# A change to a kernel

A Trainium2 kernel in Tile. Each change is traced through the code before it is run; then its result is given, and at the end why.

## The inputs

From the reference program:

~~~python
D_MODEL = 1024
BATCH = 1
SEQ = 256
DEPTH = 2
N_MIXERS = 2
ROPE_THETA = 500000.0
ROT_DIM = 16
Q_BLOCK = 128
NORM_EPS = 1e-6
NEG_INF = -1e30
DA_HEAD_DIM = 64
DA_V_DIM = 2 * DA_HEAD_DIM
DA_HEADS = D_MODEL // DA_V_DIM
NSA_HEAD_DIM = 64
NSA_HEADS = D_MODEL // NSA_HEAD_DIM
NSA_KV_GROUPS = 2
NSA_HEADS_PER_GROUP = NSA_HEADS // NSA_KV_GROUPS
NSA_CMP_BLOCK = 32
NSA_CMP_STRIDE = 16
NSA_CMP_HIDDEN = 4 * NSA_HEAD_DIM
NSA_SEL_BLOCK = 64
NSA_TOP_N = 16
NSA_WINDOW = 512
NSA_FORCE = 1e4
NSA_IN_DIM = NSA_HEADS * NSA_HEAD_DIM + 6 * NSA_KV_GROUPS * NSA_HEAD_DIM + 3 * NSA_HEADS
MOE_GROUPS = 4
MOE_EXPERTS_PER_GROUP = 8
MOE_EXPERTS = MOE_GROUPS * MOE_EXPERTS_PER_GROUP
MOE_TOP_K = 2
MOE_HIDDEN = D_MODEL // 4
N_MEM = 256
MLSTM_HEADS = 4
MLSTM_HEAD_DIM = D_MODEL // 16
MLSTM_WIDTH = MLSTM_HEADS * MLSTM_HEAD_DIM
MLSTM_CHUNK = 64
MLSTM_CONV = 4
CONF_CHANNELS = D_MODEL // 4
CONF_KERNEL = 31
FOX_HEADS = 8
FOX_HEAD_DIM = D_MODEL // 16
FOX_BLOCK = 128
def setup_inputs(seed=0):
    out = dict(first_inputs(seed))
    for name, value in second_inputs(seed + 1).items():
        if name != "x":
            out[name + "_2"] = value
    return out
def setup_inputs(seed=0):
    import zlib
    import numpy as np
    out = dict(_drawn_inputs(seed))
    spreads = {}
    factors = {'nsa_cmp_pos': 4.171,
     'nsa_cmp_b1': 8.0,
     'moe_b_group': 4.867,
     'moe_b_expert': 2.715,
     'mlstm_conv_b_2': 3.1,
     'mlstm_b_i_2': 64.0,
     'conf_ln_w_2': 3.873,
     'conf_ln_b_2': 2.941,
     'norm_xattn_w_2': 4.175,
     'norm_mem_w_2': 3.564,
     'norm_final_w_2': 8.416,
     'norm_ffn_w_2': 3.726}
    for name, (base, spread) in spreads.items():
        noise = np.random.default_rng([zlib.crc32(name.encode()), seed]).standard_normal(out[name].shape)
        drawn = base * np.exp(spread * noise) if base else spread * noise
        out[name] = __import__('jax').numpy.asarray(drawn.astype(out[name].dtype))
    for name, factor in factors.items():
        out[name] = (out[name] * factor).astype(out[name].dtype)
    return out
~~~

## The kernel

This version passes the check below. Parts that the changes do not touch are left out, as marked.

~~~python
import math
from contextlib import ExitStack
import concourse.bass as bass
import concourse.tile as tile
from concourse import mybir
from concourse.bass import ds
import concourse._compat as _compat
def _warn_once_fixed(msg, *args, **kwargs):
    kwargs.pop("level", None)
_compat.warn_once_per_call_stack = _warn_once_fixed
_compat.log.warn_once_per_call_stack = _warn_once_fixed
try:
    import concourse.bass as _b
    _b.log.warn_once_per_call_stack = _warn_once_fixed
except Exception:
    pass
F32 = mybir.dt.float32
F32R = mybir.dt.float32r
BF = mybir.dt.bfloat16
I32 = mybir.dt.int32
U32 = mybir.dt.uint32
AF = mybir.ActivationFunctionType
OP = mybir.AluOpType
AX = mybir.AxisListType
PSUM = bass.MemoryType.PSUM
# ... lines 26 to 33 stand in the diff
def interleave(*gens):
    gens = [g for g in gens if g is not None]
    while gens:
        for g in list(gens):
            try:
                next(g)
            except StopIteration:
                gens.remove(g)
def drain(g):
    if g is not None:
        for _ in g:
            pass
class Filler:
    def __init__(self, *items):
        self.items = list(items)
    def step(self, n=1):
        while n and self.items:
            try:
                next(self.items[0])
                n -= 1
            except StopIteration:
                self.items.pop(0)
    def need(self, done):
        while not done():
            assert self.items
            self.step()
    def drain(self):
        self.step(1 << 30)
class Kernel:
    def __init__(self, ctx, tc, A, out):
        self.ctx, self.tc, self.nc, self.A, self.out = ctx, tc, tc.nc, A, out
    def pool(self, name, bufs=1, psum=False, ctx=None):
        kw = {"space": PSUM} if psum else {}
        return (ctx or self.ctx).enter_context(self.tc.tile_pool(name=name, bufs=bufs, **kw))
    def get(self, a, b, srcs, key=None, keep=False):
        if key is not None and key in self.ready:
            return self.ready.pop(key)
        pool = self.wpool
        if self.more and not keep:
            pool = pool if self.nget % (NBUF + self.more[1]) < NBUF else self.more[0]
            self.nget += 1
        t = pool.tile([128, 2048], F32, name="w", tag="w")
        v = t[:, :a * b].rearrange("p (a b) -> p a b", b=b)
        for sl, src in srcs:
            self.nc.sync.dma_start(v if sl is None else sl(v), src)
        return v
    def ahead(self, key, a, b, srcs):
        self.ready[key] = self.get(a, b, srcs)
    def widen(self, ctx, n):
        self.more, self.nget = (self.pool("wmore", n, ctx=ctx), n), 0
        ctx.callback(self.narrow)
    def narrow(self):
        self.more = None
    def cols(self, w, c0, n):
        return self.get(8, n, [(None, w.rearrange("(p j) n -> p j n", j=8)[:, :, c0:c0 + n])])
    def rows(self, w, c, n=2):
        return self.get(n, w.shape[1], [(None, w[c * 128:(c + n) * 128, :].rearrange("(j p) n -> p j n", p=128))])
    def pieces(self, specs):
        for key, a, b, srcs, perm in specs:
            src = self.get(a, b, srcs, key=key)
            h = max(1, 1024 // b)
            for i in range(0, a, h):
                hi = self.split_p.tile([128, h, b], F32R, name="whi", tag="whi")
                lo = self.split_p.tile([128, h, b], F32R, name="wlo", tag="wlo")
                s = src[:, i:i + h, :]
                eng = self.nc.gpsimd if self.on_pool(self.npiece) else self.nc.vector
                self.npiece += 1
                if perm:
                    for c in range(2):
                        pv = lambda z: z.rearrange("p j (c h d) -> p j c h d", c=2, h=2)[:, :, c]
                        sv = s.rearrange("p j (h c d) -> p j h c d", c=2, h=2)[:, :, :, c]
                        self.nc.scalar.activation(pv(hi), sv, AF.Copy)
                        eng.tensor_tensor(out=pv(lo), in0=sv, in1=pv(hi).bitcast(F32), op=OP.subtract)
                else:
                    self.nc.scalar.activation(hi, s, AF.Copy)
                    f = lambda z: z.rearrange("p a b -> p (a b)")
                    fl, fs, fh = f(lo), f(s), f(hi).bitcast(F32)
                    m = h * b if eng is self.nc.gpsimd else self.share * h * b // 1024
                    if m:
                        self.nc.gpsimd.tensor_tensor(out=fl[:, h * b - m:], in0=fs[:, h * b - m:],
# ... lines 114 to 118 left out
    def feed(self, ctx, specs, bufs=3, on_pool=lambda i: i < 3, share=0):
        self.split_p = self.pool("split", bufs, ctx=ctx)
        self.gen, self.sp, self.depth = self.pieces(specs), [], bufs
        self.on_pool, self.npiece, self.share = on_pool, 0, share
        self.prime()
# ... lines 124 to 146 left out
    def setup(self):
        nc, A = self.nc, self.A
        self.ready, self.ada_done, self.more = {}, set(), None
        self.wpool = self.pool("wpool", NBUF)
# ... lines 151 to 185 left out
        self.before = c.tile([128, 128], BF, name="before")
        V.tensor_scalar(self.before, jp, 0.0, None, op0=OP.is_gt)
# ... lines 188 to 343 left out
        for tag, bufs in tags:
# ... lines 345 to 469 left out
    def causal_softmax(self, s, pool, bufs=2):
# ... lines 471 to 485 left out
    def transposed(self, ps, pool, a0, a1, bufs=2):
# ... lines 487 to 494 left out
    def diff(self, g1):
# ... lines 496 to 502 left out
        with ExitStack() as ph:
            specs = []
            for u in range(4):
                specs += [self.cspec(("q", u), w_in, u * 256), self.cspec(("k", u), w_in, 1024 + u * 256),
                          self.cspec(("v", u), w_in, 2048 + u * 256)]
            specs += [self.rspec(("o", c // 2), w_out, c) for c in range(0, 8, 2)]
            psA, ada = self.psA, self.ada_fill
            P = self.pool("diff", ctx=ph)
            oT = self.alloc_hl(P, [128, 8, 256], "oT")
            on = {}
            with ExitStack() as ph1:
# ... lines 514 to 519 left out
                self.feed(ph, specs)
# ... lines 521 to 600 left out
                    o = P.tile([128, 4, 128], F32, name="on", tag="on", bufs=2)
# ... lines 602 to 720 left out
        slot = P.tile([128, 2, n], F32, name="slot")
        V.scalar_tensor_tensor(slot, rk, 1.0, sel, op0=OP.add, op1=OP.mult)
        V.tensor_scalar(slot, slot, -1.0, None, op0=OP.add)
        over = P.tile([128, 2, n], F32, name="over")
        V.tensor_scalar(over, slot, float(cap), None, op0=OP.is_ge)
# ... lines 726 to 769 left out
    def general(self, ov, n, scale, shift, combo, wg, wu, wd, ff, gate):
        nc, V, tc = self.nc, self.nc.vector, self.tc
        nch = ff // 256
        with ExitStack() as ph:
            P = self.pool("gen", ctx=ph)
            ps = self.pool("genps", psum=True, ctx=ph)
# ... lines 776 to 812 left out
    def moe(self, l, g2, late=None):
# ... lines 814 to 822 left out
        with ExitStack() as ph:
            self.widen(ph, NMORE)
            P = self.pool("moe", ctx=ph)
# ... lines 826 to 829 left out
            with ExitStack() as ph1:
# ... lines 831 to 865 left out
                for a in [a for p in range(3) for a in pair_loads(p)][:NBUF + NMORE]:
# ... lines 867 to 869 left out
            ps = self.pool("moeps2", psum=True, ctx=ph)
            P = self.pool("moe2", ctx=ph)
# ... lines 872 to 991 left out
    def nsa(self, g1):
# ... lines 993 to 1004 left out
        with ExitStack() as ph:
            self.feed(ph, [self.cspec("kc", w_in, 1024), two("ks", 1280, 1536), two("vs", 1408, 1664),
# ... lines 1007 to 1011 left out
            ps = self.pool("nsaps", psum=True, ctx=ph)
            P = self.pool("nsa", ctx=ph)
            P1 = self.pool("nsa1", 2, ctx=ph)
# ... lines 1015 to 1213 left out
            PB = self.pool("nsaB", ctx=ph)
# ... lines 1215 to 1332 left out
    def xattn(self, l):
        nc, V, A = self.nc, self.nc.vector, self.A
        w_q, w_o = A["xattn_w_q_2"][l], A["xattn_w_o_2"][l]
        with ExitStack() as ph:
            self.feed(ph, [self.cspec(("q", u), w_q, u * 256) for u in range(2)]
                      + [self.rspec(("o", c // 2), w_o, c) for c in range(0, 4, 2)])
            P = self.pool("xat", 2, ctx=ph)
            hT = self.alloc_hl(P, [128, 8, 256], "hT")
            oT = self.alloc_hl(P, [128, 4, 256], "oT")
            ps = self.pool("xatps", psum=True, ctx=ph)
# ... lines 1343 to 1345 left out
            self.norm_T(bk, hT, self.nxT[:, l])
            Q, S, AT = {}, {}, {}
            def proj(u):
                p = mm()
                yield from self.features(("q", u), p, hT)
                q = P.tile([128, 2, 256], F32, name="q")
                nc.scalar.activation(q, p, AF.Copy)
                for c in range(2):
                    Q[2 * u + c] = q[:, c]
                yield
            def att(h):
                s = ps.tile([128, 2, 256], F32, name="s", tag="s", bufs=2)
                for qt in range(2):
                    nc.tensor.matmul(s[:, qt], Q[h][:, qt * 128:(qt + 1) * 128], self.mk[:, h], start=True, stop=True)
                p = P.tile([128, 2, 256], F32, name="p")
                nmx = self.tmp.tile([128, 2], F32, name="nmx", tag="nmx", bufs=4)
                sm = self.tmp.tile([128, 2], F32, name="sm", tag="sm", bufs=4)
                self.softmax_parts(s, 2, 256, p, nmx, sm, scale=128 ** -0.5)
                rs = self.tmp.tile([128, 2], F32, name="rs", tag="rs", bufs=4)
                V.reciprocal(rs, sm)
                for qt in range(2):
                    V.tensor_scalar(p[:, qt], p[:, qt], rs[:, qt:qt + 1], None, op0=OP.mult)
                S[h] = p
            def tr(h):
                p = S.pop(h)
                pt = ps.tile([128, 2, 256], F32, name="pt", tag="pt", bufs=2)
                for mt in range(2):
                    for qt in range(2):
                        nc.tensor.transpose(pt[:, mt, qt * 128:(qt + 1) * 128], p[:, qt, mt * 128:(mt + 1) * 128],
                                            self.ident)
                AT[h] = P.tile([128, 2, 256], F32, name="pT")
                nc.scalar.activation(AT[h], pt, AF.Copy)
            def pv(h):
                pT = AT.pop(h)
                po = ps.tile([128, 256], F32, name="po", tag="po", bufs=1)
                for mt in range(2):
                    nc.tensor.matmul(po, self.mv[:, mt, h * 128:(h + 1) * 128], pT[:, mt], start=mt == 0, stop=mt == 1)
                self.split_act(oT[0][:, h], oT[1][:, h], po)
            if l == 0:
                self.mem_first()
            fill = Filler(proj(0), proj(1), *([self.mem_prep(1, lambda: mm().rearrange("p a b -> p (a b)"))]
                                              if l == 0 else []))
            for n in range(6):
                if n < 4:
                    fill.need(lambda: n in Q)
                    att(n)
                fill.step(1 + n // 2)
                if n >= 2:
                    pv(n - 2)
                fill.step(n // 2)
                if 1 <= n <= 4:
                    tr(n - 1)
                if n == 4:
                    acc = [[mm().rearrange("p a b -> p (a b)") for _ in range(2)],
                           [ps.tile([128, 512], F32, name="acc", tag="s", bufs=2) for _ in range(2)]]
                    o = self.out_proj("o", 4, oT, acc)
                if n >= 4:
                    next(o)
            drain(o)
            if l == 0:
                kv = self.mem_kv(1, 0, lambda: next(self.banks(ps, ("pt", 2))))
                for _ in range(4):
                    next(kv)
                self.add_x(acc)
                drain(kv)
                return
            self.route_prep(8, self.nffnT[:, 1], None, None)
            xT = P.tile([128, 2, 8, 128], F32, name="xT", bufs=1)
            bk = self.banks(ps, ("pt", 2), ("pt", 2), ("mm", 3), ("mm", 3))
            pl = ps.tile([128, 512], F32, name="pl", tag="po", bufs=1)
            self.add_x(acc, after=self.route_rows(8, xT, bk, pl))
            self.route_logits(8, xT, False)
    def ffn(self):
        nc, V, A = self.nc, self.nc.vector, self.A
        wg, wu, wd = A["ffn_w_gate_2"][0], A["ffn_w_up_2"][0], A["ffn_w_down_2"][0]
        n = wg.shape[1] // 256
        with ExitStack() as ph:
            specs = []
            for i in range(n + 1):
                if i < n:
# ... lines 1426 to 1432 stand in the diff
            self.norm_T(self.banks(ps, *[(f"acc{t}{h}", 1) for t in range(2) for h in range(2)], *[("gu", 4)] * 4),
                        hT, self.nffnT[:, 0])
            acc = [[ps.tile([128, 512], F32, name=f"acc{t}{h}") for h in range(2)] for t in range(2)]
            AT = {}
            def down(i):
                aT = AT.pop(i)
                w = [self.piece(("d", i))[0] for _ in range(2)]
                for t in range(2):
                    for h in range(2):
                        for q in range(2):
                            self.mm3(acc[t][h], tuple(z[:, q, t * 128:(t + 1) * 128] for z in aT),
                                     tuple(z[:, h * 512:(h + 1) * 512] for z in w[q]), i + q == 0,
                                     i == n - 1 and q == 1)
            for i in range(n):
                pp = []
                for nm in "gu":
                    p = ps.tile([128, 2, 256], F32, name="pgu", tag="gu", bufs=4)
                    drain(self.features((nm, i), p, hT))
                    pp.append(p)
                sg = P.tile([128, 2, 256], F32, name="sg")
                nc.scalar.activation(sg, pp[0], AF.Silu)
                V.tensor_tensor(out=sg, in0=pp[1], in1=sg, op=OP.mult)
                AT[i] = (P.tile([128, 2, 256], F32R, name="ah"), P.tile([128, 2, 256], F32R, name="al"))
                self.split_act(AT[i][0], AT[i][1], sg)
                if i >= 1:
                    down(i - 1)
            down(n - 1)
            kv = self.mem_kv(1, 1, lambda: next(self.banks(ps, ("gu", 4))))
            for _ in range(4):
                next(kv)
            self.add_x(acc)
            drain(kv)
    def add_u(self, s, h, start):
        w = self.ident[:, h:h + 1].to_broadcast([128, 128])
        for qt in range(2):
            self.nc.tensor.matmul(s[:, 128 * qt:128 + 256 * qt], w, self.uT[:, :128 * (qt + 1)],
                                  start=start and qt == 0, stop=False, skip_group_check=True)
    def mixer_load(self, l):
        nc, A, r0, c0 = self.nc, self.A, 0, 0
        for key, n in (("mlstm_conv_w_2", 16), ("mlstm_conv_b_2", 4), ("conf_conv_w_2", 62), ("conf_conv_b_2", 2),
                       ("conf_ln_w_2", 2), ("conf_ln_b_2", 2), ("mlstm_norm_w_2", 2)):
            src = A[key][l]
            pat = "(c p) -> c p" if len(src.shape) == 1 else "k (c p) -> (k c) p"
            nc.gpsimd.dma_start(self.mrows[r0:r0 + n], src.rearrange(pat, p=128))
            r0 += n
        for key, n in (("mlstm_b_i_2", 4), ("mlstm_b_f_2", 4), ("fox_b_f_2", 8)):
            b = A[key]
            nc.gpsimd.dma_start(self.mbias[:, c0:c0 + n],
                                bass.AP(tensor=b.tensor, offset=b.offset + l * n, ap=[[0, 128], [1, n]]))
            c0 += n
    def mixer(self, l, first=None):
        nc, V, A = self.nc, self.nc.vector, self.A
        w_in, w_out = A["w_in_2"][l], A["w_out_2"][l]
        w_in3 = w_in.rearrange("(p j) n -> p j n", j=8)
        with ExitStack() as ph:
            specs = [self.cspec(("glu", i), w_in, 1032 + i * 256) for i in (1, 0)]
            specs.append(("gates", 8, 128, [(lambda z: z[:, :, 0:64], w_in3[:, :, 968:1032]),
                                            (lambda z: z[:, :, 64:128], w_in3[:, :, 3024:3088])], False))
            specs += [self.cspec(("qk", i), w_in, i * 256) for i in range(2)]
            specs += [self.cspec(("mvo", i), w_in, 512 + i * 256) for i in range(2)]
            for i in range(2):
                specs += [self.cspec(("fq", i, k), w_in, 1544 + 512 * k + 256 * i) for k in range(2)]
# ... lines 1495 to 1501 stand in the diff
            hT = self.alloc_hl(P, [128, 8, 256], "hT")
            cv = P.tile([128, 90], F32, name="cv")
            rows, bias = self.mrows, self.mbias
            def mm():
                return ps.tile([128, 2, 256], F32, name="mm", tag="mm", bufs=3)
            def bank():
                return mm().rearrange("p a b -> p (a b)")
            def scores():
                return ps.tile([128, 2, 512], F32, name="s", tag="s", bufs=1)
            def col(base, stride=1):
                return lambda c, k=0: cv[:, base + stride * k + c:base + stride * k + c + 1]
            mcw, mcb, ccw = col(0, 4), col(16), col(20, 2)
            ccb, lnw, lnb, mnw = col(82), col(84), col(86), col(88)
            uT = self.uT = P.tile([128, 256], F32, name="uT")
            eM = P.tile([128, 2, 4], F32, name="eM")
            Wm = P.tile([128, 4, 384], F32, name="Wm")
            mqk = P.tile([128, 4, 256], F32, name="mqk")
            mvo, fv = (g.rearrange("p (t n) -> p t n", t=2) for g in self.gb)
            u = P.tile([128, 2, 286], F32, name="u")
            hc = P.tile([128, 2, 256], F32, name="hc")
            num = P.tile([128, 2, 4, 64], F32, name="num")
            den = P.tile([128, 2, 4], F32, name="den")
            D = set()
            if l == 0:
                for _ in self.banks(ps, ("pt", 2), ("pt", 2), ("s", 1)):
                    pass
                drain(self.mem_prep(0, bank))
                first()
# ... lines 1530 to 1536 stand in the diff
                drain(kv)
            def glu():
                V.memset(u[:, :, 0:30], 0.0)
                for i in (1, 0):
                    p = mm()
                    yield from self.features(("glu", i), p, hT)
                    if i == 1:
                        nc.scalar.activation(u[:, :, 30:286], p, AF.Sigmoid)
                        yield
                V.tensor_tensor(out=u[:, :, 30:286], in0=p, in1=u[:, :, 30:286], op=OP.mult)
            def conv_glu():
                for q in range(2):
                    V.tensor_scalar(hc[:, q], u[:, q, 0:256], ccw(q, 0), ccb(q), op0=OP.mult, op1=OP.add)
                for k in range(1, 31):
                    for q in range(2):
                        V.scalar_tensor_tensor(hc[:, q], u[:, q, k:k + 256], ccw(q, k), hc[:, q], op0=OP.mult,
                                               op1=OP.add)
                    if k % 2 == 0:
                        yield
            def gates():
                p = mm()
                drain(self.features("gates", p, hT, n=1))
                gT = P.tile([128, 256], F32, name="gT")
                nc.scalar.activation(gT, p[:, 0], AF.Copy)
                yield
                p = mm()
                for t in range(2):
                    nc.tensor.transpose(p[:, t, 0:128], gT[:, t * 128:(t + 1) * 128], self.ident)
                G = P.tile([128, 2, 16], F32, name="G")
                for i in range(2):
                    V.tensor_tensor(out=G[:, :, 8 * i:8 * i + 8], in0=p[:, :, 56 + 64 * i:64 + 64 * i],
                                    in1=bias[:, None, 8 * i:8 * i + 8].to_broadcast([128, 2, 8]), op=OP.add)
                f = G[:, :, 4:16]
                nl = P.tile([128, 2, 12], F32, name="nl")
                e = P.tile([128, 2, 12], F32, name="ge")
                V.tensor_scalar(nl, f, -1.0, None, op0=OP.mult)
                V.tensor_tensor(out=e, in0=nl, in1=f, op=OP.max)
                nc.scalar.activation(e, e, AF.Exp, scale=-1.0)
                nc.scalar.activation(e, e, AF.Ln, bias=1.0)
                V.scalar_tensor_tensor(nl, nl, 0.0, e, op0=OP.max, op1=OP.add)
                ip = P.tile([128, 2, 12], F32, name="ip")
                V.memset(ip, 0.0)
                V.tensor_copy(ip[:, :, 0:4], G[:, :, 0:4])
                V.memset(uT, 0.0)
                yield
                yield
                p = mm()
                pu = p[0:12, 0]
                nc.tensor.matmul(pu, nl[:, 0], self.tri, start=True, stop=False)
                nc.tensor.matmul(pu[:, 128:256], nl[:, 1], self.tri[:, 0:128], start=False, stop=False)
                for t in range(2):
                    nc.tensor.matmul(pu[:, t * 128:(t + 1) * 128], ip[:, t], self.ident, start=False, stop=t == 1)
                V.tensor_copy(uT[0:12], pu)
                pc = mm()
                nc.tensor.matmul(pc[:, 0, 0:4], self.tri[:, 0:128], nl[:, 0, 0:4], start=True, stop=True)
                nc.tensor.matmul(pc[:, 1, 0:4], self.ones, nl[:, 0, 0:4], start=True, stop=False)
                nc.tensor.matmul(pc[:, 1, 0:4], self.tri[:, 0:128], nl[:, 1, 0:4], start=False, stop=True)
                nM = P.tile([128, 2, 4], F32, name="nM")
                V.tensor_copy(eM, pc[:, :, 0:4])
                yield
                for a in range(2):
                    s = scores()
                    for i in range(2):
                        self.add_u(s[:, i], 2 * a + i, True)
                        self.add_mask(s[:, i])
                    for qt in range(2):
                        sq = s[:, :, 128 * qt:128 + 256 * qt]
                        m = nM[:, qt, 2 * a:2 * a + 2]
                        V.tensor_reduce(m, sq, axis=AX.X, op=OP.max)
                        V.tensor_scalar(m, m, 0.0, -1.0, op0=OP.max, op1=OP.mult)
                        for i in range(2):
                            nc.scalar.activation(Wm[:, 2 * a + i, 128 * qt:128 + 256 * qt], sq[:, i], AF.Exp,
                                                 bias=m[:, i:i + 1])
                    yield
                V.tensor_tensor(out=eM, in0=eM, in1=nM, op=OP.add)
                nc.scalar.activation(eM, eM, AF.Exp)
            def conv_qk():
                for i in range(2):
                    p = mm()
                    yield from self.features(("qk", i), p, hT)
# ... lines 1617 to 1725 left out
                p = mm()
                for c in range(2):
                    for t in range(2):
                        nc.tensor.transpose(p[:, t, c * 128:(c + 1) * 128], hc[:, c, t * 128:(t + 1) * 128], self.ident)
                st = P.tile([128, 2, 6], F32, name="cst")
                ag = P.tile([128, 2, 2], F32, name="cag")
                for t in range(2):
                    V.bn_stats(st[:, t], p[:, t])
                    V.bn_aggr(ag[:, t], st[:, t])
                rs = P.tile([128, 2], F32, name="crs")
                V.tensor_scalar(rs, ag[:, :, 1], 1e-6, None, op0=OP.add)
                r = self.tmp.tile([128, 16], F32, name="rstd", tag="rstd")[:, 0:2]
                self.rsqrt(r, rs)
                cr = P.tile([128, 2, 256], F32, name="cr", tag="raw")
                for t in range(2):
                    V.tensor_scalar(cr[:, t], p[:, t], ag[:, t, 0:1], r[:, t:t + 1], op0=OP.subtract, op1=OP.mult)
                yield
                p = mm()
                for c in range(2):
                    for t in range(2):
                        nc.tensor.transpose(p[:, c, t * 128:(t + 1) * 128], cr[:, t, c * 128:(c + 1) * 128], self.ident)
                d = P.tile([128, 2, 256], F32, name="cd", tag="raw")
                for c in range(2):
                    nc.scalar.activation(d[:, c], p[:, c], AF.Silu, scale=lnw(c), bias=lnb(c))
                self.split_act(cat[0][:, 2:4], cat[1][:, 2:4], d)
                yield
            pr = mm()
            nc.tensor.transpose(pr[:, 0, 0:90], rows[0:90], self.ident[0:90, 0:90])
            V.tensor_copy(cv, pr[:, 0, 0:90])
            drain(glu())
            cg = Filler(conv_glu())
            g = gates()
            next(g)
            fill = Filler(conv_qk(), *[rows_proj("mvo", i, mvo, AF.Sigmoid if i else AF.Copy) for i in range(2)],
                          fox_proj(0), rows_proj("fv", 0, fv), fox_proj(1), rows_proj("fv", 1, fv),
                          *[self.mem_kv(l, c, bank) for c in range(1 + l, 4)])
            fill.step()
            next(g)
            for _ in g:
                fill.step()
                cg.step()
            ends = Filler(mlstm_end())
            for n in range(6):
                if n == 0:
                    fill.need(lambda: ("mvo", 1) in D)
                qk(n)
                cg.step(2)
                if n >= 2:
                    pv(n - 2)
                fill.step(2)
                if n >= 4:
                    ends.step()
                if n >= 1:
                    tr(n - 1)
                cg.step(2)
                fill.step(2)
            cg.drain()
            pv(4)
            ends.drain()
            fill.step()
            tr(5)
            ends = conf_end()
            next(ends)
            fill.step(3)
            drain(ends)
            fill.drain()
            acc = self.acc_of(ps, mm)
            o = self.out_proj("o", 8, cat, acc)
            next(o)
            pv(5)
            drain(o)
            self.add_x(acc)
    def moe2(self):
        nc, V, A = self.nc, self.nc.vector, self.A
        wg, wu, wd = A["moe_w_gate_2"][0], A["moe_w_up_2"][0], A["moe_w_down_2"][0]
        TH = ((0, 1024), (1024, 1024), (2048, 768))
        def gu_tile(w, e, th, i):
            c0, n = TH[th]
            return 2, n, [(None, w[e].rearrange("(p j) n -> p j n", j=8)[:, 2 * i:2 * i + 2, c0:c0 + n])]
        def d_tile(e, th, i):
# ... lines 1806 to 1811 stand in the diff
            sc = self.nffnT[:, 1]
            with ExitStack() as ph1:
                P1 = self.pool("moeB1", ctx=ph1)
                combo = P1.tile([128, 2, 8], F32, name="combo")
                with ExitStack() as ph2:
                    ps = self.pool("moeBps", 2, psum=True, ctx=ph2)
                    lg, r = self.lg[:, :, 0:8], self.rr
                    def rows(t):
                        self.scaled_hl(xnh[:, t], xnl[:, t], self.x[:, t], r[:, t:t + 1])
                    oh, e = self.top2(P1, lg, 8, self.iota)
                    rows(0)
                    comb, sel, selb = self.combine(P, oh, e, 8, None)
                    slot, over = self.rank_slots(P, ps, sel, selb, 8, CAP2, ov, lambda: rows(1))
                    V.tensor_tensor(out=combo, in0=comb, in1=over, op=OP.mult)
                for w, nm in ((wg, "g"), (wu, "u")):
                    for i in range(4):
                        self.ahead((nm, 0, 0, i), *gu_tile(w, 0, 0, i))
                self.general(ov, 8, sc, None, combo, wg, wu, wd, 2816, None)
            stages = [(e, th) for e in range(8) for th in range(3)]
            specs = []
            for i, (e, th) in enumerate(stages):
                specs += [((nm, e, th, k),) + gu_tile(w, e, th, k) + (False,) for nm, w in (("g", wg), ("u", wu))
# ... lines 1834 to 1840 stand in the diff
            HT, OHS, ST, AT, YY = {}, {}, {}, {}, {}
            def onehot(o):
                t_ = P.tile([128, 2, 2, CAP2], F32R, name="oho", tag="oho", bufs=2)
                for t in range(2):
                    V.tensor_tensor(out=t_[:, t], in0=self.iota[:, None, 0:CAP2].to_broadcast([128, 2, CAP2]),
                                    in1=slot[:, t, 2 * o:2 * o + 2, None].to_broadcast([128, 2, CAP2]),
                                    op=OP.is_equal)
                OHS[o] = t_.rearrange("p t e s -> p t (e s)")
                HT[o] = (P.tile([128, 8, 256], F32R, name="hTh", tag="hTh", bufs=2),
                         P.tile([128, 8, 256], F32R, name="hTl", tag="hTl", bufs=2))
            def gather(o, j2):
                pg = ps.tile([128, 2, 256], F32, name="pg", tag="misc", bufs=2)
                for q in range(2):
                    k = 0
                    for t in range(2):
                        for xx in (xnh, xnl):
                            nc.tensor.matmul(pg[:, q], xx[:, t, 2 * j2 + q::8], OHS[o][:, t], start=k == 0,
                                             stop=k == 3)
                            k += 1
                for q in range(2):
                    j = 2 * j2 + q
                    self.scaled_hl(HT[o][0][:, j], HT[o][1][:, j], pg[:, q], sc[:, j:j + 1])
            def prep(e):
                o, q = divmod(e, 2)
                oh = OHS[o][:, :, q * 128:(q + 1) * 128].bitcast(F32)
                pt = ps.tile([128, 512], F32, name="poh", tag="misc", bufs=2)
                for t in range(2):
                    nc.tensor.transpose(pt[:, t * 128:(t + 1) * 128], oh[:, t], self.ident)
                for t in range(2):
                    nc.tensor.matmul(pt[:, 256:257], oh[:, t], comb[:, t, e:e + 1], start=t == 0, stop=t == 1)
                s = P.tile([128, 256], F32R, name="ohT", tag="ohT", bufs=3)
                V.tensor_copy(s, pt[:, 0:256])
                cw = P.tile([128, 1], F32, name="cw", tag="cw", bufs=3)
                V.tensor_copy(cw, pt[:, 256:257])
                ST[e] = (s, cw)
            def gu(e, th, nm):
                c0, n = TH[th]
                o, q = divmod(e, 2)
                w = wg if nm == "g" else wu
                p = ps.tile([128, 2, 512], F32, name="p" + nm, tag="p" + nm)
                for i in range(4):
                    for jj in range(2):
                        wt = self.piece((nm, e, th, i))[0]
                        j = 2 * i + jj
                        h = tuple(z[:, j, q * 128:(q + 1) * 128] for z in HT[o])
                        for b in range(2):
                            m = min(512, n - 512 * b)
                            self.mm3(p[:, b, 0:m], h, tuple(z[:, b * 512:b * 512 + m] for z in wt), j == 0, j == 7)
                return p
            def act(e, th, pg, pu):
                n = TH[th][1]
                a = P.tile([128, 1024], F32, name="act", tag="act")
                for b in range(2):
                    m = min(512, n - 512 * b)
                    ab = a[:, b * 512:b * 512 + m]
                    nc.scalar.activation(ab, pg[:, b, 0:m], AF.Silu)
                    V.scalar_tensor_tensor(ab, pu[:, b, 0:m], ST[e][1], ab, op0=OP.mult, op1=OP.mult)
                AT[e, th] = a
            def tr(e, th):
                n = TH[th][1]
                nj = n // 128
                a = AT[e, th]
                aT = (P.tile([128, 8, 128], F32R, name="aTh", tag="aTh"),
                      P.tile([128, 8, 128], F32R, name="aTl", tag="aTl"))
                for j0 in range(0, nj, 4):
                    m = min(4, nj - j0)
                    pt = ps.tile([128, 4, 128], F32, name="pat", tag="misc", bufs=2)
                    for j in range(m):
                        nc.tensor.transpose(pt[:, j], a[:, j0 + j:n:nj], self.ident)
                    hi, lo = aT[0][:, j0:j0 + m], aT[1][:, j0:j0 + m]
                    nc.scalar.activation(hi, pt[:, 0:m], AF.Copy)
                    V.tensor_tensor(out=lo, in0=pt[:, 0:m], in1=hi.bitcast(F32), op=OP.subtract)
                AT[e, th] = aT
            def down(e, th):
                nj = TH[th][1] // 128
                aT = AT.pop((e, th))
                if th == 0:
                    YY[e] = [ps.tile([128, 512], F32, name=f"y{h}") for h in range(2)]
                for i in range(nj // 2):
                    for q in range(2):
# ... lines 1921 to 2067 left out
~~~

## The check

Each version is built for the chip and then run in the instruction-level simulator with its race detector on. The run must end, and the outputs must be finite and agree with the reference within bounds. A version can fail by a data race, a semaphore race, a deadlock, NaN or inf, wrong values, a read of memory that it has not written, or a refusal by the build. The simulator fills memory that was never written with NaN and refuses most reads of bytes that still belong to an earlier tile. Tile gives a tile its slot at its first write; tiles of one tag take their slots in the order in which the code first writes them, while other ready work may be reordered; a deadlock over slots is found when the kernel is built.

## Change 1, to the kernel above

~~~diff
--- before.py
+++ after.py
@@ -26,8 +26,8 @@
 NEG = -1e30
 CAP = 64
 CAP2 = 128
-NBUF = 8
-NMORE = 6
+NBUF = 7
+NMORE = 7
 STOP = None
 class Stop(Exception):
     pass
@@ -1426,7 +1426,7 @@
                     specs += [self.cspec(("g", i), wg, i * 256), self.cspec(("u", i), wu, i * 256)]
                 if i:
                     specs.append(self.rspec(("d", i - 1), wd, 2 * (i - 1)))
-            self.feed(ph, specs)
+            self.feed(ph, specs, 4)
             P = self.pool("ffn", 2, ctx=ph)
             hT = (P.tile([128, 8, 256], F32R, name="hTh", bufs=1), P.tile([128, 8, 256], F32R, name="hTl", bufs=1))
             ps = self.pool("ffnps", psum=True, ctx=ph)
@@ -1495,7 +1495,7 @@
                 specs.append(self.cspec(("fv", i), w_in, 2568 + 256 * i))
             specs += [self.rspec(("o", c // 2), w_out, c) for c in range(0, 8, 2)]
             if l:
-                self.feed(ph, specs)
+                self.feed(ph, specs, 4)
             ps = self.pool("mixps", psum=True, ctx=ph)
             P = self.pool("mix", ctx=ph)
             cat = self.alloc_hl(P, [128, 8, 256], "cat")
@@ -1530,7 +1530,7 @@
                 kv = self.mem_kv(0, 0, bank)
                 for _ in range(4):
                     next(kv)
-                self.feed(ph, specs)
+                self.feed(ph, specs, 4)
             bk = self.banks(ps, *[("pt", 2)] * 2, ("po", 1), ("s", 1), *[("mm", 3)] * 2, *[("pt", 2)] * 2)
             self.norm_T(bk, hT, self.nmixT[:, l])
             if l == 0:
@@ -1806,6 +1806,7 @@
             c0, n = TH[th]
             return 2, 1024, [(None, wd[e][c0:c0 + n].rearrange("(p j) d -> p j d", j=n // 128)[:, 2 * i:2 * i + 2])]
         with ExitStack() as ph:
+            self.widen(ph, 2)
             P = self.pool("moeB", ctx=ph)
             xnh, xnl = self.alloc_hl(P, [128, 2, 1024], "mx")
             ov = P.tile([1, 9], I32, name="ov2")
@@ -1834,7 +1835,6 @@
                           for k in range(4)]
                 for s in ([stages[i - 1]] if i else []) + ([(7, 2)] if i == 23 else []):
                     specs += [(("d",) + s + (k,),) + d_tile(*s, k) + (False,) for k in range(TH[s[1]][1] // 256)]
-            self.widen(ph, 1)
             self.feed(ph, specs, 4)
             ps = self.pool("moeBps2", psum=True, ctx=ph)
             P = self.pool("moeB2", ctx=ph)
~~~

### Trace

1. The diff, hunk by hunk.
 - Constants: `NBUF` 8 to 7, `NMORE` 6 to 7; these size `wpool` and the `wmore` pool of `moe`, tag "w", 8192 bytes per slot.
 - `ffn`: `self.feed(ph, specs, 4)`, so `split` has 4 slots per tag "whi"/"wlo" instead of 3.
 - `mixer`: the same, in the `if l:` and the `l == 0` branch.
 - `moe2`: `self.widen(ph, 2)` moves to the top of the `with`, replacing `self.widen(ph, 1)` before the feed.

2. Bytes. A "w" slot is 2048 × 4 = 8192 bytes per partition. A split slot is h·b ≤ 1024 elements, 4096 bytes each for hi and lo, so one more `bufs` adds 8192 bytes. In ffn and mixer, `wpool` loses 8192 and `split` gains 8192: net 0. In `moe`, `wpool` + `wmore` is 14 slots before and after: net 0. In `diff`, `nsa`, `xattn`: minus 8192. In the second part of `moe2`: 7 + 2 = 9 slots against 8 + 1 = 9: net 0. In the first part of `moe2`, including `general`: 7 + 2 = 9 against 8, plus 8192 bytes while `moeB`, `moeB1` and `gen` are live. The `gen` allocations are left out, so this total cannot be formed.

3. Does that first part outgrow the second? During the second part live are `moeB`, `split` with 4 × 8192 = 32768, and `moeB2`. `moeB2` has, among others, hTh/hTl 2 × 2 × 8192 = 32768, oho 2 × 4 × 128 × 4 = 4096, act 4096, aTh/aTl 8192, ohT 3 × 1024. With `split` these listed tiles come to about 85 KB. In the first part `moeB1` and `gen` take that place. The allocations in `general` depend on lines left out, but its `nch = ff // 256` chunk form suggests 256-wide chunks. Nothing printed shows it near the limit.

4. Does `ahead` fill more than the slots? In `moe2`, eight `ahead` calls (g and u, four each) run before `general`. Each `get` has `keep=False`. With `more = (pool, 2)` and `nget` from 0, the modulus is 7 + 2 = 9: calls 0 to 6 go to `wpool`, call 7 to `wmore`. So all eight fit. In the passing code `more` was None there, and eight filled all of `wpool` of 8. With NBUF 7 and no widening the eighth would wait for a slot; the moved line covers that.

5. What does `general` then take? Its weight loads are in left-out lines. In the passing code all eight `wpool` slots were held by ahead tiles not read until after `general`, so a `get` inside `general` before those reads would have needed a slot whose release comes later in program order. Since that built, `general` presumably takes weights from its own pool. If it does call `get`, call 8 goes to the ninth slot and call 9 to `wpool` slot 0, still held; that would have been stuck before too.

6. Rotation after `general`: is `nget` consistent? The specs consume keys `("g",0,0,k)` and `("u",0,0,k)` from `self.ready`, popping without a count. The next `get` is number 8: 8 % 9 = 8, into `wmore` slot 1, free. Number 9: `wpool` slot 0, held by ("g",0,0,0), which `pieces` has read earlier. Order of first use equals order of release if the ahead order g0..g3,u0..u3 matches the spec order. The specs read `for nm, w in (("g", wg), ("u", wu)) for k in range(4)`: it matches.

7. Does `moe` prefetch fit? `[:NBUF + NMORE]` is 14 before and after, and modulus 7 + 7 = 14 gives seven to each pool. Each pool has exactly seven.

8. Nested context: `widen` enters `wmore` on `ph` first, then `narrow` is pushed as a callback; exit runs LIFO: narrow before the pool closes, and `moeB`, `split` close before `wmore`. Before the change the pool opened after `moeB`. Pool order is a stack either way: `ph1` and `ph2` close inside.

9. Do other prefetches count on eight `wpool` slots? `mixer`, `ffn`, `xattn` and `diff` go through `feed` and `pieces`, where each raw tile is read by its split before later ones are needed. `depth = bufs` in `feed` governs `prime`, whose lines are left out; with 4 it primes for four split slots, as `moe2` passes 4 already. `mem_prep`, `mem_first` and `mem_kv` may take `get` tiles with `keep`; these are left out. `keep=True` in widened phases goes to `wpool`, without counting.

10. `split` at 4 in `mixer`: `down` in ffn pops two pieces at once, `w = [self.piece(("d", i))[0] for _ in range(2)]`. More slots loosen this order. `on_pool` is `i < 3` by piece number, unchanged.

11. Operands, dtypes and PSUM use are unaltered; Tile generates the waits. The riskiest new access is call 9 into `wpool` slot 0, closed by the earlier split reads of ("g",0,0,0). The residual risk is space in `general` and a left-out holder of eight tiles. The forecast is a pass.

Verdict before the run: it passes the check (chance of passing: 77 in 100).

### Result

The version passed the check.

## Why change 1 passed

A near version deadlocked:

~~~text
DeadlockException: Deadlock detected!
Tile w_14283 (needed by I-14284, InstDMACopy from kernel.py::78) is waiting for a slot of tag 'w' (without tag= or offset=, a tile's tag is its name) of pool 'wpool' (bufs=7); all of that tag's slots are held by w_14269, w_14271, w_14273, w_14275, w_14277, w_14279, w_14281.
If the tiles on a line above must be live at the same time, raise bufs= for their tag or give some of them another tag.
  line 2063, in kernel: with _tile.TileContext(nc) as tc:
~~~

From that version to this one:

~~~diff
--- before.py
+++ after.py
@@ -1807,4 +1807,5 @@
             return 2, 1024, [(None, wd[e][c0:c0 + n].rearrange("(p j) d -> p j d", j=n // 128)[:, 2 * i:2 * i + 2])]
         with ExitStack() as ph:
+            self.widen(ph, 2)
             P = self.pool("moeB", ctx=ph)
             xnh, xnl = self.alloc_hl(P, [128, 2, 1024], "mx")
@@ -1835,5 +1836,4 @@
                 for s in ([stages[i - 1]] if i else []) + ([(7, 2)] if i == 23 else []):
                     specs += [(("d",) + s + (k,),) + d_tile(*s, k) + (False,) for k in range(TH[s[1]][1] // 256)]
-            self.widen(ph, 2)
             self.feed(ph, specs, 4)
             ps = self.pool("moeBps2", psum=True, ctx=ph)
~~~

The weakest place is the prefetch in `moe2`. Eight `self.ahead(...)` calls, four "g" and four "u", take raw tiles before `self.general(...)`. Their readers come only with the later `feed`. With `NBUF = 7`, `wpool` alone has seven slots.

`self.widen(ph, 2)`, now above these calls, resets `nget` to 0 and sets the modulus to 7 + 2 = 9. Calls 0 to 6 go to `wpool`, call 7 to `wmore`. The tiles are popped from `self.ready` in the order they were loaded, so call 9 returns to `wpool` slot 0 only after the piece that reads it.

The near version called `widen` after the prefetch, so `more` was None and every `get` used `wpool`. Its message shows `w_14283` waiting for tag 'w' of `wpool` (bufs=7), with seven tiles held, ids stepping by two. The seven held tiles and the waiting one are the eight consecutive prefetches: the message does not name the loop, but the waiting instruction is the `dma_start` in `get`, and moving `self.widen(ph, 2)` above these calls, the only difference, removed the deadlock. The deciding rule comes from the code and the message: tiles live at once cannot exceed their tag's slots. The earlier kernel was protected by `NBUF = 8`.

On a chip. No chip run of this version is shown, and a pass in the simulator leaves that open.

The trace in hindsight. The forecast was right. Step 4 decided it: eight calls, modulus 9, seven into `wpool` and the eighth into `wmore`; its remark that without widening "the eighth would wait for a slot" is what the near run reports. The recount agrees: 14 slots in `moe`, 9 in the second part of `moe2`, 84992 bytes for the tiles listed in step 3. Steps 3, 5, 9 and 10 rested on left-out lines or a guess, chiefly that `general` takes weights from its own pool and that `prime` suits four buffers. The result settles the doubts over space and over another holder of eight tiles for this build; it does not show what `general` allocates.

To carry over. When a change shrinks a tile pool and moves the call that adds an overflow pool, count the prefetches issued before their first reader and check that the overflow pool is already active at the first of them.
